# A change to a kernel

A Trainium2 kernel in Tile. Each change is traced through the code before it is run; then its result is given, and at the end why.

## The inputs

From the reference program:

~~~python
D_MODEL = 1024
BATCH = 1
SEQ = 256
DEPTH = 2
N_HEADS = 16
HEAD_DIM = D_MODEL // N_HEADS
CONV_WIDTH = 31
D_FF = ((8 * D_MODEL // 3) + 127) // 128 * 128
N_EXPERTS = 8
TOP_K = 2
Q_BLOCK = 128
EPS = 1e-6
N_A_LAYERS = (DEPTH + 1) // 2
N_B_LAYERS = DEPTH - N_A_LAYERS
N_DENSE = (DEPTH + 1) // 2
N_MOE = DEPTH // 2
FORGET_BIAS_MEAN = 2.0
DEPTH_2 = 1
HEAD_DIM_2 = 64
MIX_WIDTH = D_MODEL
ATT_HEADS = 8
GDN_HEADS = 8
ATT_WIDTH = ATT_HEADS * HEAD_DIM_2
GDN_WIDTH = GDN_HEADS * HEAD_DIM_2
MOBA_BLOCK = 256
MOBA_TOPK = 3
MOBA_QCHUNK = 32
GDN_CHUNK = 64
CONV_WIDTH_2 = 4
D_FF_2 = 4 * D_MODEL
REL_BUCKETS = 32
REL_MAX_EXACT = 16
REL_MAX_DIST = 128
IN_SIZES = [ATT_WIDTH, ATT_WIDTH, ATT_WIDTH, 3 * GDN_WIDTH, GDN_WIDTH, GDN_HEADS, GDN_HEADS]
IN_COLS = sum(IN_SIZES)
_drawn_inputs = setup_inputs
def setup_inputs(seed=0):
    out = dict(first_inputs(seed))
    for name, value in second_inputs(seed + 1).items():
        if name != "x":
            out[name + "_2"] = value
    return out
def setup_inputs(seed=0):
    import zlib
    import numpy as np
    out = dict(_drawn_inputs(seed))
    spreads = {}
    factors = {}
    for name, (base, spread) in spreads.items():
        noise = np.random.default_rng([zlib.crc32(name.encode()), seed]).standard_normal(out[name].shape)
        drawn = base * np.exp(spread * noise) if base else spread * noise
        out[name] = __import__('jax').numpy.asarray(drawn.astype(out[name].dtype))
    for name, factor in factors.items():
        out[name] = (out[name] * factor).astype(out[name].dtype)
    return out
~~~

## The kernel

This version passes the check below. Parts that the changes do not touch are left out, as marked.

~~~python
from contextlib import ExitStack
import concourse.bass as bass
import concourse.tile as tile
from concourse import mybir
from concourse._compat import with_exitstack
F32 = mybir.dt.float32
F32R = mybir.dt.float32r
I32 = mybir.dt.int32
AF = mybir.ActivationFunctionType
ALU = mybir.AluOpType
AX = mybir.AxisListType
P = 128
T = 256
D = 1024
KD = D // P
FF = 2816
FF2 = 4096
NE = 8
# ... lines 19 to 22 left out
SPAN = CW + 1 - 4 + T
# ... lines 24 to 27 left out
def _const_tables():
    import numpy as np
    p = np.arange(P)
    eye = np.eye(P, dtype=np.float32)
# ... lines 32 to 34 left out
    def put(name, a):
        nonlocal pos
        a = np.ascontiguousarray(a, dtype=np.float32).reshape(P, -1)
        cols[name] = (pos, pos + a.shape[1])
        parts.append(a)
        pos += a.shape[1]
    put("ident", eye)
    put("flip", eye[::-1])
# ... lines 43 to 46 left out
    put("causT", np.where(p[None, :] >= p[:, None], 0.0, NEG))
    put("iota", np.tile(1 + p[None, :], (P, 1)))
    ind = np.zeros((P, 8, 16))
    for b in range(8):
        ind[:64, b, 2 * b] = 1
        ind[64:, b, 2 * b + 1] = 1
    put("ind", ind)
    e = np.arange(NE)
    put("low", np.tile((e[None, :] < e[:, None]).reshape(1, 64), (P, 1)))
    put("qsc", np.where(p < 8, 0.125, 1.0)[:, None])
    put("eps", np.full((P, 1), EPS))
    nmain = pos
# ... lines 59 to 73 stand in the diff
    large = 16 + (np.log(np.maximum(dd, 1).astype(np.float32) / np.float32(16)) / np.float32(math.log(128 / 16))
                  * np.float32(16)).astype(np.int32)
    large = np.minimum(large, 31)
    bucket = np.where(dd < 16, dd, large)
    oh = np.zeros((32, 2, 384), np.float32)
    oh[:, 0] = (np.arange(32)[:, None] == bucket[None, :]) * (d >= 0)[None, :]
    oh[:8, 1] = np.where(d >= 0, 0.0, NEG)[None, :]
    sel = np.zeros((48, 8, P), np.float32)
    for b in range(8):
# ... lines 83 to 86 left out
    level = np.concatenate(lparts, axis=1)
    return main, cols, level, lv, oh.reshape(32, 768), sel.reshape(48, 8 * P)
_MAIN, _COLS, _LEVEL, _LV, _OH, _SEL = _const_tables()
@with_exitstack
def kernel_body(ctx: ExitStack, tc: tile.TileContext, ins: dict, out: bass.AP):
    nc = tc.nc
    pe, act, dve, pool = nc.tensor, nc.scalar, nc.vector, nc.gpsimd
    cpool = ctx.enter_context(tc.tile_pool(name="consts", bufs=1))
# ... lines 95 to 101 left out
    def nm(s):
        uid[0] += 1
        return f"{s}_{uid[0]}"
    def b4(s, dt=F32, cols=1024):
        return apool.tile([P, cols], dt, tag="b4", name=nm(s))
    def bank(s, tag="mm"):
        return psum.tile([P, 512], F32, tag=tag, name=nm(s))
    def wk(s, cols, dt=F32, rows=P):
        if cols <= 256:
            return kpool.tile([rows, cols], dt, tag="t1", name=nm(s), bufs=7)
        assert cols <= 518
        return kpool.tile([rows, cols], dt, tag="t2", name=nm(s), bufs=9)
    def sm(s, cols, rows=P, bufs=None):
        return spool.tile([rows, cols], F32, tag=s, name=nm(s), **({"bufs": bufs} if bufs else {}))
    def f(ap):
        return ap.bitcast(F32)
    def v3(t, n):
        return t.rearrange("p (a b) -> p a b", b=n)
    def mm(o, l, r, start, stop):
        pe.matmul(o, l, r, start=start, stop=stop, skip_group_check=True)
    def mm3(o, L, R, first, last):
        mm(o, L[0], R[0], first, False)
        mm(o, L[0], R[1], False, False)
        mm(o, L[1], R[0], False, last)
    def tt(o, a, b, op, eng=None):
        return (eng or dve).tensor_tensor(out=o, in0=a, in1=b, op=op)
    def stt(o, a, s, b, op0, op1, **kw):
        return dve.scalar_tensor_tensor(o, a, s, b, op0=op0, op1=op1, **kw)
# ... lines 130 to 133 left out
    def split(hi, lo, src, eng=None):
        act.activation(hi, src, AF.Copy)
        tt(lo, src, f(hi), ALU.subtract, eng)
# ... lines 137 to 140 left out
    for tb in range(2):
# ... lines 142 to 145 left out
    def C(name):
        a, b = _COLS[name]
        return cm[:, a:b]
    ident = C("ident")
# ... lines 150 to 162 left out
    def bc4(s, name):
        t = b4(s)
        late(lambda: bcast_load(t, ins["rows"][_ROWS.index(name):_ROWS.index(name) + 1, :], D))
        return t
# ... lines 167 to 177 left out
    def wraw(ap):
        raw = wpool.tile([P, 2048], F32, tag="raw", name=nm("raw"), bufs=RAW_BUFS)
        nc.sync.dma_start(raw, ap)
        return [raw[:, c:c + CV] for c in range(0, 2048, CV)]
# ... lines 182 to 186 left out
    def wload(ap, n, eng=None, raw=None, act_slots=False):
        raw = raw or wraw(ap)
        H, L = [], []
        for e, r in zip(eng if isinstance(eng, tuple) else (eng, eng), raw):
            if act_slots:
                hi, lo = b4("whi", F32R), b4("wlo", F32R)
            else:
                hi = wpool.tile([P, CV], F32R, tag="whi", name=nm("whi"), bufs=HL_BUFS)
                lo = wpool.tile([P, CV], F32R, tag="wlo", name=nm("wlo"), bufs=HL_BUFS)
            with ExitStack() as order:
                for i in hold:
                    order.enter_context(tc.issue_after(i))
                split(hi, lo, r, e)
            for j in range(0, CV, n):
                H.append(hi[:, j:j + n])
                L.append(lo[:, j:j + n])
        return H, L
    def wcols(w, c, eng=None):
        return wload(w[c], 256, eng)
    def wrows(w, c, eng=None):
        return wload(w[c], D, eng)
# ... lines 208 to 215 left out
        ps_ = [bank(tag)[:, :T] for _ in range(2)]
# ... lines 217 to 220 left out
    def lin_small(w, n, hT, R, scale=1.0):
# ... lines 222 to 226 left out
        ps_ = bank("psm")
# ... lines 228 to 233 left out
    def lin_tok(ps_, W, hT, n=256):
        for tb in range(2):
# ... lines 236 to 247 left out
    def new_acc():
        return [[bank("acc", "acc") for _ in range(2)] for _ in range(2)]
    def rsqrt_mean(ss, tb, scale=1.0 / D):
# ... lines 251 to 265 left out
    class Feed:
# ... lines 267 to 291 left out
        def take(self, key, make):
            w = self.pre.pop(key, make)
            return w() if callable(w) else w
# ... lines 295 to 322 left out
        def R(self, scale=1.0):
# ... lines 324 to 332 left out
        def R2(self, scale=1.0):
# ... lines 334 to 338 left out
        for tb in range(2):
# ... lines 340 to 349 left out
    def add_residual(acc, x, nxt):
        new = [b4("x") for _ in range(2)]
        def done(tb, nh):
# ... lines 353 to 357 left out
    def add_normed(acc, g, x, nxt):
        new = [b4("x") for _ in range(2)]
        mg = [b4("mg") for _ in range(2)]
        ss = [sm(f"pss{tb}", 2) for tb in range(2)]
        def done(tb, nh):
            c = slice(nh * 512, (nh + 1) * 512)
            square_sum(ss[tb][:, nh:nh + 1], acc[tb][nh])
            if nh == 0:
                ts(ss[tb][:, 0:1], ss[tb][:, 0:1], 1.0 / D, EPS, ALU.mult, ALU.add)
            else:
                sv, r = sm("psv", 1), sm(f"rstdp{tb}", 1)
                stt(sv, ss[tb][:, 1:2], 1.0 / D, ss[tb][:, 0:1], ALU.mult, ALU.add)
                pool.tensor_tensor(out=r, in0=sv, in1=mhalf, op=ALU.pow)
            tt(mg[tb][:, c], acc[tb][nh], g[:, c], ALU.mult)
            if nh == 0:
                return
            for h in range(2):
                c = slice(h * 512, (h + 1) * 512)
                stt(new[tb][:, c], mg[tb][:, c], r, x[tb][:, c], ALU.mult, ALU.add)
                if not nxt:
                    (nc.sync if h else nc.scalar).dma_start(out[tb * P:(tb + 1) * P, c], new[tb][:, c])
            if nxt and tb:
                for t in range(2):
                    for h in range(2):
                        nxt.piece(t, h, new[t])
        return new, done
    rsel = []
    def row_sel():
        if not rsel:
            rsel.append(cpool.tile([P, 16], F32R, name="rsel"))
            for r0 in range(0, P, 32):
                pool.tensor_copy(rsel[0][r0:r0 + 32], ident[0:32, 0:16])
        return rsel[0]
    def two_parts(src, n):
        t = wk("parts", T, F32R, rows=64)
        pool.tensor_copy(t[0:32], ident[0:32, P - 1:P].to_broadcast([32, T]))
        act.activation(t[0:n], src, AF.Copy)
        tt(t[32:32 + n], src, f(t[0:n]), ALU.subtract)
        return t[0:32 + n]
    def softplus_into(dst, y, n, rows=P):
        ab = sm("sp_a", n, rows, bufs=1)
        stt(ab, y, -1.0, y, ALU.mult, MX)
        e = sm("sp_e", n, rows, bufs=1)
        act.activation(e, ab, AF.Exp, scale=-1.0)
        z = sm("sp_z", n, rows, bufs=1)
        ts(z, e, 2.0, None, ALU.add)
# ... lines 404 to 409 left out
        for c in (15, 13, 11, 9, 7, 5, 3):
            stt(a, a, 1.0 / c, z2, ALU.add, ALU.mult)
        stt(a, a, 1.0, z, ALU.add, ALU.mult)
        m = sm("sp_m", n, rows, bufs=1)
        ts(m, y, 0.0, None, MX)
        stt(dst, a, 2.0, m, ALU.mult, ALU.add)
# ... lines 416 to 418 left out
    def mixer_consts(step):
        if step == 0:
            gfin[0] = bc4("gfin", "final_norm")
            ohn = mixc["ohn"] = apool.tile([32, 768], F32, tag="b4", name="ohn")
            late(lambda: pool.dma_start(ohn, ins["c_oh"]))
            mixc["rb"] = sm("rb", 8, 32, bufs=1)
            late(lambda: pool.dma_start(mixc["rb"], ins["rel_bias_2"]))
            mixc["lev"] = b4("lev")
            late(lambda: pool.dma_start(mixc["lev"][:, :_LEVEL.shape[1]], ins["c_level"]))
            mixc["hsel0"] = apool.tile([48, 8 * P], F32, tag="b4", name="hsel0")
            late(lambda: pool.dma_start(mixc["hsel0"], ins["c_sel"]))
        elif step == 1:
# ... lines 431 to 433 left out
            p1 = bank("rel")
            mm(p1[:8, :384], mixc["rb"], ohn[:, :384], True, True)
            r1 = wk("relrow", 384, rows=8)
            tt(r1, p1[:8, :384], ohn[:8, 384:768], ALU.add)
            scr = dpool.tile([8, 384], F32, name="relscr")
            pool.dma_start(scr, r1)
            sa = scr[:, :]
            mixc["tmp"] = [b4("reltmp") for _ in range(2)]
            for i in range(2):
                pool.dma_start(v3(mixc["tmp"][i], 256), bass.AP(tensor=sa.tensor, offset=sa.offset + i * 4 * 384,
                                                                ap=[[1, P], [384, 4], [1, 256]]))
        else:
            mixc["rel"] = [b4("relB") for _ in range(2)]
            for i in range(2):
                for c in range(2):
# ... lines 449 to 460 stand in the diff
            else:
                finish(acc, Wi, kt, False, done)
    dp = (dve, pool)
    W_IN_ENG = [dve] * 8
    CONV_DVE, CONV_PE = (0, 1, 2), (3, 4, 5, 6, 7)
    def conv_block(x, feed, nxt):
        hT = feed.views[0]
        w_in = ins["conv_w_in"]
        us = [b4("u", cols=2 * (CPAD + T)) for _ in range(4)]
# ... lines 470 to 474 left out
        co = [b4("co") for _ in range(2)]
# ... lines 476 to 478 left out
        nc.sync.dma_start(w4, ins["taps4"])
        eye = w4[:, 256:288][:, None, :].to_broadcast([P, 32, 32])
        def taps_dve(cb, j0=0, j1=CW):
            for j in range(j0, j1):
                if j:
                    stt(cv[cb], uv[cb][:, j + 1:j + 1 + T], dw(j, cb), cv[cb], ALU.mult, ALU.add)
                else:
                    ts(cv[cb], uv[cb][:, 1:1 + T], dw(0, cb), V("conv_b_dw", cb), ALU.mult, ALU.add)
        def shift(cb, scr):
            U = wpool.tile([P, 2048], F32, tag="raw", name=nm("ush"), bufs=RAW_BUFS)[:, :4 * SPAN]
            base = scr[:, cb % 2 * (CPAD + T):(cb % 2 + 1) * (CPAD + T)]
            row = 2 * (CPAD + T)
            for s_ in range(4):
                src = bass.AP(tensor=base.tensor, offset=base.offset + s_, ap=[[row, 32], [32 * row, 4], [1, SPAN]])
                pool.dma_start(v3(U[s_ * 32:(s_ + 1) * 32], SPAN), src)
            shifted[cb] = v3(U, SPAN)
        def taps_pe(cb):
# ... lines 496 to 500 left out
            act.activation(cv[cb], pc[:, :T], AF.Identity, bias=V("conv_b_dw", cb))
        for i in range(4):
            ps_ = [bank("pa"), bank("pg")]
            for j in range(2):
                lin_feat(ps_[j], feed.take(("in", 4 * j + i), lambda: wcols(w_in, 4 * j + i, W_IN_ENG[2 * i + j])), hT)
            for c in range(2):
                cb = 2 * i + c
                sg = kpool.tile([P, T], F32, tag="R", name=nm("sg"), bufs=2)
                sig = act.activation(sg, ps_[1][:, c * T:(c + 1) * T], AF.Sigmoid, bias=V("conv_b_in", 8 + cb))
                stt(uv[cb][:, CPAD:], ps_[0][:, c * T:(c + 1) * T], V("conv_b_in", cb), sg, ALU.add, ALU.mult)
            on_pe = [cb for cb in (2 * i, 2 * i + 1) if cb in CONV_PE]
            if on_pe:
                scr = dpool.tile([P, 2 * (CPAD + T)], F32, name=f"uscr{i}")
                pool.dma_start(scr, us[i])
                for cb in on_pe:
                    shift(cb, scr)
                    diag[cb] = b4("diag")
                    tt(v3(diag[cb], 32), eye, w4[:, cb * 32:(cb + 1) * 32][:, :, None].to_broadcast([P, 32, 32]), ALU.mult)
        hold[:] = [sig.ins]
# ... lines 520 to 526 left out
    def conv_tail(x, cv, co, s4, nxt):
# ... lines 528 to 541 left out
        pr = bank("plr")
        for tb in range(2):
# ... lines 544 to 554 left out
        for tb in range(2):
# ... lines 556 to 559 left out
        acc = new_acc()
        new, done = add_residual(acc, xb, nxt)
# ... lines 562 to 564 left out
    def ffn_block(x, feed, nxt):
        hT = feed.views[0]
        wg, wu, wd = ins["ffn_w_gate"], ins["ffn_w_up"], ins["ffn_w_down"]
        acc = new_acc()
        n = FF // 256
        new, done = add_residual(acc, x, nxt)
        pend = None
        def down(c, kt):
            W = wrows(wd, c)
# ... lines 574 to 579 left out
        for c in range(n):
# ... lines 581 to 593 left out
            pend = (c, [(hi[:, j * T:(j + 1) * T], lo[:, j * T:(j + 1) * T]) for j in range(2)])
        down(*pend)
        return new
    def att_scores(hp, qT, kT, add_bias, mask_of):
        res = []
        for j in range(2):
            h = 2 * hp + j
            s = slice(j * 64, (j + 1) * 64)
            ps_ = bank("sc")
            if add_bias:
                add_bias(ps_[:, 0:384], h)
            mm(ps_[:, 0:P], qT[s, 0:P], kT[s, 0:P], not add_bias, True)
            mm(ps_[:, P:P + T], qT[s, P:T], kT[s, :], not add_bias, True)
            sc = wk("sc", 384)
            mx = sm("mx", 2)
            m0, m1 = mask_of(h)
            dve.tensor_tensor_reduce(out=sc[:, 0:P], in0=ps_[:, 0:P], in1=m0, scale=1.0, scalar=-3.0e38,
                                     op0=ALU.add, op1=MX, accum_out=mx[:, 0:1])
            dve.tensor_tensor_reduce(out=sc[:, P:], in0=ps_[:, P:P + T], in1=m1, scale=1.0, scalar=-3.0e38,
                                     op0=ALU.add, op1=MX, accum_out=mx[:, 1:2])
            ts(mx, mx, -1.0, None, ALU.mult)
            se = sm("se", 2)
            act.activation(sc[:, 0:P], sc[:, 0:P], AF.Exp, bias=mx[:, 0:1], accum_out=se[:, 0:1])
            act.activation(sc[:, P:], sc[:, P:], AF.Exp, bias=mx[:, 1:2], accum_out=se[:, 1:2])
            dve.reciprocal(out=se, in_=se)
            ts(sc[:, 0:P], sc[:, 0:P], se[:, 0:1], None, ALU.mult)
            ts(sc[:, P:], sc[:, P:], se[:, 1:2], None, ALU.mult)
            res.append(sc)
        return res
    def att_values(hp, probs, vtok, ohi, olo):
        po = bank("po", "acc")
        pTs = []
        for j in range(2):
            pt = bank("pt")
            for i in range(3):
                pe.transpose(pt[:, i * P:(i + 1) * P], probs[j][:, i * P:(i + 1) * P], ident)
            pT = wk("pT", 384)
            act.activation(pT, pt[:, :384], AF.Copy)
            pTs.append(pT)
        for j in range(2):
            s = slice(j * 64, (j + 1) * 64)
            vc = slice((2 * hp + j) * 64, (2 * hp + j + 1) * 64)
            mm(po[s, 0:T], vtok[0][:, vc], pTs[j][:, 0:T], True, False)
            mm(po[s, P:T], vtok[1][:, vc], pTs[j][:, T:384], False, True)
        split(ohi, olo, po[:, :T])
    def forget_block(x, feed, nxt):
# ... lines 640 to 645 left out
        ohi, olo = hT_tiles("o")
        oT = hT_view(ohi, olo)
# ... lines 648 to 652 left out
        pend = {}
# ... lines 654 to 690 left out
        def v_chunk(i):
            ps_ = bank("pv")
            lin_tok(ps_, wcols(w_kvf, 4 + i), hkv)
            for tb in range(2):
                act.activation(vt[tb][:, i * 256:(i + 1) * 256], ps_[:, tb * 256:(tb + 1) * 256], AF.Copy,
                               scale=feed.rs[tb])
# ... lines 697 to 706 left out
        for step in "q0 s0 s1 q1 o0 v1 o1 s2 s3 k2 o2 q2 o3 v2 s4 s5 k3 o4 q3 o5 s6 s7 v3 o6 o7".split():
            {"k": k_chunk, "q": q_chunk, "v": v_chunk, "s": scores, "o": values}[step[0]](int(step[1]))
        acc = new_acc()
        new, done = add_residual(acc, x, nxt)
# ... lines 711 to 749 left out
    def moe_block(x, feed, nxt):
# ... lines 751 to 755 left out
        for tb in range(2):
# ... lines 757 to 763 left out
        g4, e4 = [t.rearrange("p (t a b) -> p t a b", t=2, a=NE) for t in (gt_, eq_)]
# ... lines 765 to 776 left out
        def one_hots(e):
            G = [wk("G", T, F32R) for _ in range(2)]
# ... lines 779 to 807 left out
        def scatter(acc, yhi, ylo, GT, gate, bk, after=None):
# ... lines 809 to 821 left out
        def overflow():
# ... lines 823 to 831 left out
            def run():
                most = nc.values_load(cint[0:1, 0:1], min_val=0, max_val=T, skip_runtime_bounds_check_because=
                                      "a count of at most 256 tokens, used in a comparison only")
                with tc.If(most > P):
# ... lines 836 to 842 left out
                    g2, xh, xl, wh, wl, mt = [b4("ov", F32R) for _ in range(6)]
                    wr, sg = b4("ovw"), b4("ovs")[:, 0:256]
                    pka = sm("pke", 4, bufs=1)
                    r2 = sm("rs2", 1, bufs=1)
                    p1, p2 = bank("ov"), bank("ov")
# ... lines 848 to 852 left out
                    with tc.For_i(0, NE) as ev:
# ... lines 854 to 858 left out
                        def half(w, c, h):
                            if w is moe_gu:
                                src = w[bass.ds(ev, 1)].rearrange("e c h p n -> (e c h) p n")[2 * c + h // 2]
                            else:
                                src = w[bass.ds(ev, 1)].rearrange("e c p n -> (e c) p n")[c]
# ... lines 864 to 918 left out
        pend = None
        start(0)
        for e in range(NE):
            for c in range(NCH):
                J = jobs[e]
                pgu = bank("pgu")
                for m in range(2):
                    W = feed.take((m, e, c), lambda: wload(moe_gu[e][c][m], 512))
                    for j in range(4):
                        k = 4 * m + j
                        mm3(pgu, (J["xg"][0][k], J["xg"][1][k]), (W[0][j], W[1][j]), k == 0, k == KD - 1)
                    if m == 0 and pend:
                        transposes(pend)
                sg = wk("msg", 256)
                gated(sg, pgu, J["r"])
                if pend:
                    down(pend)
                pend = dict(e=e, c=c, sg=sg)
                if (e, c) == (0, 0):
# ... lines 938 to 940 left out
                    for tb in range(2):
                        cc = slice(tb * NE, (tb + 1) * NE)
                        ts(nm1[:, tb:tb + 1], m8[:, tb * NE:tb * NE + 1], -1.0, None, ALU.mult)
                        act.activation(ex[:, cc], lg[:, cc], AF.Exp, bias=nm1[:, tb:tb + 1])
                        stt(gates[:, cc], ex[:, cc], 1.0, sel[:, cc], ALU.mult, ALU.mult, accum_out=den[:, tb:tb + 1])
# ... lines 946 to 955 left out
        transposes(pend)
        if nxt:
            nxt.load()
        down(pend)
        return x
    class FinalFeed(Feed):
# ... lines 962 to 967 left out
        def stat(self, tb, x):
# ... lines 969 to 976 left out
            r2 = rsqrt_mean(q, f"g{tb}")
            r = sm(f"rr{tb}", 1)
            tt(r, r1, r2, ALU.mult)
            self.xg[tb], self.r1[tb], self.rs[tb] = xg, r1, r
        def base(self):
            for tb in range(2):
                ts(self.xg[tb], self.xg[tb], self.r1[tb], None, ALU.mult)
            return self.xg
    def mixer_block(x, feed, nxt):
        hT = feed.views[0]
# ... lines 987 to 997 stand in the diff
        def gdn_chunk(i):
            ps_ = bank("pqkv")
            lin_feat(ps_, chunk(6 + i), hT)
            pad = wk("cpad", 2 * (T + 3))
            p3_ = pad.rearrange("p (c t) -> p c t", c=2)
            pool.memset(p3_[:, :, 0:3], 0.0)
            tt(p3_[:, :, 3:], v3(ps_, T), feed.R2(), ALU.mult)
            for c in range(2):
                cb = 2 * i + c
                o = qkv[i // 2][:, ((i % 2) * 2 + c) * T:((i % 2) * 2 + c + 1) * T]
                ts(o, p3_[:, c, 0:T], V("conv_w_2", cb), None, ALU.mult)
                for j in range(1, 4):
                    stt(o, p3_[:, c, j:j + T], V("conv_w_2", j * 12 + cb), o, ALU.mult, ALU.add)
            o = qkv[i // 2][:, (i % 2) * 512:(i % 2 + 1) * 512]
            act.activation(o, o, AF.Silu)
        def gate_chunk(i):
            ps_ = bank("pz")
            lin_feat(ps_, chunk(12 + i), hT)
            z = zs[:, i * 512:(i + 1) * 512]
            tt(v3(z, T), v3(ps_, T), feed.R2(), ALU.mult)
            act.activation(z, z, AF.Silu)
        def qk_chunk(m, i):
            ps_ = bank("paq")
            lin_feat(ps_, chunk(2 * m + i), hT)
            tt(v3((aq, ak)[m][:, i * 512:(i + 1) * 512], T), v3(ps_, T), feed.R2(1.0 if m else 0.125), ALU.mult)
        def v_chunk(i):
            ps_ = bank("pav")
            lin_tok(ps_, chunk(4 + i), hT)
# ... lines 1026 to 1034 stand in the diff
        for tb in range(2):
            pe.transpose(pab[:, tb * 16:(tb + 1) * 16], abT[:16, tb * P:(tb + 1) * P], ident[0:16, 0:16])
        ya = sm("ya", 16, bufs=1)
        beta = sm("beta", 16, bufs=1)
        pab3 = v3(pab[:, :32], 16)
        tt(v3(ya, 8), pab3[:, :, 0:8], dtb[:, None, :].to_broadcast([P, 2, 8]), ALU.add)
        act.activation(v3(beta, 8), pab3[:, :, 8:16], AF.Sigmoid)
        gg = sm("gg", 16, bufs=1)
        softplus_into(gg, ya, 16)
# ... lines 1044 to 1052 stand in the diff
        mm(pg[:, 16:24], C("ones"), gg[:, 0:8], True, True)
        mm(pg[:8, 256:384], gg[:, 0:8], C("tri"), True, True)
        mm(pg[:8, 384:512], gg[:, 8:16], C("tri"), True, True)
        ngc = sm("ngc", 16, bufs=1)
        ts(ngc, pg[:, 0:16], -1.0, None, ALU.mult)
# ... lines 1058 to 1071 stand in the diff
                b = i * 4 + c
                mm(pn[:16, :T], v3(C("ind"), 16)[:, b, :], sqs[i][:, c * T:(c + 1) * T], b == 0, b == 7)
        rn = wk("rn", T, rows=16)
        act.activation(rn, pn[:16, :T], AF.Sqrt, bias=C("eps")[:16])
# ... lines 1076 to 1082 stand in the diff
                for cc in range(2):
                    b = i * 4 + c + cc
# ... lines 1085 to 1220 stand in the diff
        for b in range(4):
            mm(pn2[:8, :T], v3(C("ind"), 16)[:, b, 0:8], osq[:, b * T:(b + 1) * T], b == 0, b == 3)
        rn2 = wk("rn2", T, rows=8)
        act.activation(rn2, pn2[:8, :T], AF.Sqrt, scale=1.0 / 64, bias=C("eps")[:8])
# ... lines 1225 to 1244 stand in the diff
        return bass.AP(tensor=a.tensor, offset=a.offset, ap=[a.ap[0], [2 * P, 2], [1, P]])
    def mlp_block(x, feed, nxt):
        hT = feed.views[0]
        gp = bc4("gpost", "post_mlp_norm_2")
        wu, wd = ins["w_up_2"], ins["w_down_2"]
        acc = new_acc()
        n = FF2 // 256
        new, done = add_normed(acc, gp, x, nxt)
        pend = None
        def down(c, kt):
            W = wrows(wd, c)
            if nxt and c == n - 1:
                nxt.load()
            if c < n - 1:
                lin_rows(acc, W, kt, c == 0)
            else:
                finish(acc, W, kt, False, done)
        for c in range(n):
            Wu = feed.take(("u", c), lambda: wcols(wu, c))
            rl = wk("fsg", 512)
            if c == 0:
                for nb, pu in enumerate(lin_first("pu", Wu, hT)):
                    stt(rl[:, nb * T:(nb + 1) * T], pu, 0.0, feed.R(), MX, ALU.mult)
            else:
                pu = bank("pu")
                lin_feat(pu, Wu, hT)
                stt(v3(rl, T), v3(pu, T), 0.0, feed.R2(), MX, ALU.mult)
            tt(rl, rl, rl, ALU.mult, pool)
            hi = wk("fhi", 512, F32R)
            lo = wk("flo", 512, F32R)
            split(hi, lo, rl)
            if pend:
                down(*pend)
            pend = (c, [(hi[:, j * T:(j + 1) * T], lo[:, j * T:(j + 1) * T]) for j in range(2)])
        down(*pend)
        return new
    def feed_of(st):
        fd = {"A": lambda: Feed(gain_of("mix_norm")), "B": lambda: Feed(gain_of("ffn_norm")),
              "C": lambda: Feed(gain_of("kv_norm"), gain_of("mix_norm", KD)), "D": RouteFeed,
              "F": FinalFeed, "G": lambda: Feed(gain_of("pre_mlp_norm_2"))}[st]()
        if st == "A":
            fd.early = {("in", 0): lambda: wcols(ins["conv_w_in"], 0)}
        elif st == "D":
            for i, (m, c) in enumerate(MOE_EARLY):
                ap, n = (moe_d[0][c], D) if m == 2 else (moe_gu[0][c][m], 512)
                key = ("d" if m == 2 else m, 0, c)
                if i < MOE_HL:
                    fd.early[key] = lambda ap=ap, n=n: wload(ap, n)
                else:
                    def later(ap=ap, n=n):
                        raw = wraw_act(ap)
                        return lambda: wload(None, n, None, raw)
# ... lines 1297 to 1304 stand in the diff
              ("G", mlp_block)]
    x, feed = xs, feed_of("A")
    feed.load()
    load_rest()
    feed.whole(x)
    for i, (st, fn) in enumerate(blocks):
        nxt = feed_of(blocks[i + 1][0]) if i + 1 < len(blocks) else None
        x = fn(x, feed, nxt)
        feed = nxt
# ... lines 1314 to 1321 left out
_ROWS = ["conv_b_out", "final_norm", "post_mix_norm_2", "post_mlp_norm_2"]
_SMALL = {"b_f": (0, 16), "router_b": (16, 8), "dt_bias_2": (24, 8), "A_log_2": (32, 8)}
def _lay_out(inputs):
# ... lines 1325 to 1331 left out
    def rows(w):
        lead, n = w.shape[:-2], w.shape[-2] // 256
        return np.moveaxis(w.reshape(lead + (n, 2, P, D)), -3, -2).reshape(lead + (n, P, 2048))
# ... lines 1335 to 1344 left out
    taps4 = np.concatenate([taps4.reshape(P, 256), np.tile(np.eye(32, dtype=np.float32), (4, 1))], axis=1)
    for n, k in _VECS:
        v = g[n].reshape(-1, P) if n != "gdn_norm_w_2" else np.tile(g[n].reshape(1, 64), (1, 2))
        assert v.shape[0] == k
        vec.append(v.T)
    r = np.stack([g[n].reshape(-1) for n in _ROWS])
    smalls = np.concatenate([g[n].reshape(1, -1) for n in _SMALL], axis=1)
    w_in_2 = g["w_in_2"][0]
    feeds = dict(
        x=g["x"][0], vecs=np.concatenate(vec, axis=1), rows=r, smalls=smalls, taps4=taps4, c_main=_MAIN, c_level=_LEVEL, c_oh=_OH, c_sel=_SEL,
        rel_bias_2=g["rel_bias_2"].T, router_w=thin(g["router_w"][0]), w_f=padded(g["w_kvf"][:, 2 * D:]),
        w_ab_2=padded(w_in_2[:, 3584:]), w_kvf=cols(g["w_kvf"][:, :2 * D]), w_in_2=cols(w_in_2[:, :3584]),
        conv_w_in=cols(g["conv_w_in"][0]), w_q=cols(g["w_q"][0]), ffn_w_gate=cols(g["ffn_w_gate"][0]),
        ffn_w_up=cols(g["ffn_w_up"][0]), w_up_2=cols(g["w_up_2"][0]), moe_w_gu=pairs(g["moe_w_gate"][0], g["moe_w_up"][0]),
        conv_w_out=rows(g["conv_w_out"][0]), w_o=rows(g["w_o"][0]),
        ffn_w_down=rows(g["ffn_w_down"][0]), moe_w_down=rows(g["moe_w_down"][0]), w_out_2=rows(g["w_out_2"][0]),
        w_down_2=rows(g["w_down_2"][0]))
    return {k: np.ascontiguousarray(v) for k, v in feeds.items()}
_OUT = ((T, D), "float32")
# ... lines 1364 to 1379 left out
~~~

## The check

Each version is built for the chip and then run in the instruction-level simulator with its race detector on. The run must end, and the outputs must be finite and agree with the reference within bounds. A version can fail by a data race, a semaphore race, a deadlock, NaN or inf, wrong values, a read of memory that it has not written, or a refusal by the build. The simulator fills memory that was never written with NaN and refuses most reads of bytes that still belong to an earlier tile. Tile gives a tile its slot at its first write; tiles of one tag take their slots in the order in which the code first writes them, while other ready work may be reordered; a deadlock over slots is found when the kernel is built.

## Change 1, to the kernel above

~~~diff
--- before.py
+++ after.py
@@ -59,15 +59,12 @@
     lv = {}
     lpos = 0
     lparts = []
-    for s in (1, 2, 4, 8, 16, 32, 64):
-        m = ((p[:, None] // (2 * s)) == (p[None, :] // (2 * s))) & ((p[:, None] // s) % 2 == 0) & (
-            (p[None, :] // s) % 2 == 1)
-        for nm, a in ((("m", s), m), (("mT", s), m.T)):
-            if nm[0] == "m" and s > 1:
-                continue
-            lv[nm] = (lpos, lpos + P)
-            lparts.append(a.astype(np.float32))
-            lpos += P
+    rw, cl = (p % 64)[:, None], np.arange(64)[None, :]
+    for key, a in [("eye", rw == cl)] + [(s, (rw // (2 * s) == cl // (2 * s)) & ((cl // s) % 2 == 0) & ((rw // s) % 2 == 1))
+                                         for s in (1, 2, 4, 8, 16, 32)]:
+        lv[key] = (lpos, lpos + 64)
+        lparts.append(a.astype(np.float32))
+        lpos += 64
     d = 255 - np.arange(384)
     dd = np.maximum(d, 0)
     import math
@@ -449,12 +446,12 @@
                     p2 = bank("rel")
                     mm(p2, C("flip"), mixc["tmp"][i][:, c * 512:(c + 1) * 512], True, True)
                     act.activation(mixc["rel"][i][:, c * 512:(c + 1) * 512], p2, AF.Copy)
-    def rows_all(acc, W, hT, done, nxt, ahead=()):
+    def rows_all(acc, W, hT, done, nxt, ahead=(), begin=0):
         ahead = list(ahead)
-        for i in range(4):
+        for i in range(begin, 4):
             kt = [(hT[0][2 * i + j], hT[1][2 * i + j]) for j in range(2)]
             Wi = ahead.pop(0) if ahead else W(i)
-            if nxt and i == (0 if nxt.soon else 3):
+            if nxt and i == (begin if nxt.soon else 3):
                 nxt.load()
             if i < 3:
                 lin_rows(acc, Wi, kt, i == 0)
@@ -987,11 +984,11 @@
         x = feed.base()
         w = ins["w_in_2"]
         relB, lev, hsel = mixc["rel"], mixc["lev"], mixc["hsel"]
-        def LV(*key):
+        def LV(key, n):
             a, b = _LV[key]
-            return lev[:, a:b]
+            return lev[:, None, a:b].to_broadcast([P, n, 64])
         def chunk(i):
-            return feed.take(("w", i), lambda: wcols(w, i, (dve, pool)))
+            return feed.take(("w", i), lambda: wcols(w, i, dve))
         qkv = [b4("qkv") for _ in range(3)]
         zs = b4("zs")
         aq, ak, av = b4("aq"), b4("ak"), b4("av")
@@ -1026,9 +1023,21 @@
             for tb in range(2):
                 act.activation(av[:, tb * 512 + i * 256:tb * 512 + (i + 1) * 256], ps_[:, tb * 256:(tb + 1) * 256], AF.Copy,
                                scale=feed.rs[tb])
-        gdn_chunk(2)
+        ohi, olo = [b4("ohi", F32R)], [b4("olo", F32R)]
+        def mask_of(h):
+            t = relB[h // 4][:, (h % 4) * T:(h % 4 + 1) * T]
+            return t[:, P:T], t
+        pend = []
+        def att_step(hp):
+            if hp < 4:
+                pend.append((hp, att_scores(hp, aq[:, hp * T:(hp + 1) * T], ak[:, hp * T:(hp + 1) * T], None, mask_of)))
+            if hp > 0:
+                h_, pr = pend.pop(0)
+                o = slice(h_ * T, (h_ + 1) * T)
+                att_values(h_, pr, [av[:, 0:512], av[:, 512:1024]], ohi[0][:, o], olo[0][:, o])
+        qk_chunk(0, 0)
         abT = lin_small(ins["w_ab_2"], 16, hT, feed.R)
-        qk_chunk(0, 0)
+        qk_chunk(1, 0)
         dtb = bc_small("dt_bias_2")
         alog = bc_small("A_log_2")
         pab = bank("pab")
@@ -1044,9 +1053,8 @@
         ea = sm("ea", NH2, bufs=1)
         act.activation(ea, alog, AF.Exp)
         stt(v3(gg, 8), v3(gg, 8), -1.0, ea[:, None, :].to_broadcast([P, 2, 8]), ALU.mult, ALU.mult)
-        gdn_chunk(3)
-        qk_chunk(1, 0)
-        gdn_chunk(0)
+        gdn_chunk(2)
+        v_chunk(0)
         pg = bank("pgc")
         for tb in range(2):
             mm(pg[:, tb * 8:(tb + 1) * 8], C("tri"), gg[:, tb * 8:(tb + 1) * 8], True, True)
@@ -1058,14 +1066,20 @@
         rem = sm("rem", 8, bufs=1)
         tt(rem, pg[:, 16:24], ngc[:, 0:8], ALU.add)
         gcT = two_parts(pg[:8, 256:512], 8)
-        v_chunk(0)
+        att_step(0)
+        gdn_chunk(3)
+        att_step(1)
+        qk_chunk(0, 1)
+        gdn_chunk(0)
+        qk_chunk(1, 1)
+        att_step(2)
         gdn_chunk(1)
-        gate_chunk(0)
-        gdn_chunk(4)
+        v_chunk(1)
+        att_step(3)
         sqs = [b4("gsq") for _ in range(2)]
         for i in range(2):
             act.activation(sqs[i], qkv[i], AF.Square)
-        gdn_chunk(5)
+        gdn_chunk(4)
         pn = bank("pn")
         for i in range(2):
             for c in range(4):
@@ -1076,7 +1090,8 @@
         dve.reciprocal(out=rn, in_=rn)
         ts(rn, rn, C("qsc")[:16], None, ALU.mult)
         rn = two_parts(rn, 16)
-        gate_chunk(1)
+        gdn_chunk(5)
+        att_step(4)
         for i in range(2):
             for c in range(0, 4, 2):
                 ps_ = bank("pbc")
@@ -1085,136 +1100,185 @@
                     mm(ps_[:, cc * T:(cc + 1) * T], hsel[0:48, b * P:(b + 1) * P], rn, True, True)
                 tt(qkv[i][:, c * T:(c + 2) * T], qkv[i][:, c * T:(c + 2) * T], ps_, ALU.mult)
         qk = qkv
-        ohi, olo = [b4("ohi", F32R)], [b4("olo", F32R)]
-        def mask_of(h):
-            t = relB[h // 4][:, (h % 4) * T:(h % 4 + 1) * T]
-            return t[:, P:T], t
-        pend = []
-        def att_step(hp):
-            if hp < 4:
-                pend.append((hp, att_scores(hp, aq[:, hp * T:(hp + 1) * T], ak[:, hp * T:(hp + 1) * T], None, mask_of)))
-            if hp > 0:
-                h_, pr = pend.pop(0)
-                o = slice(h_ * T, (h_ + 1) * T)
-                att_values(h_, pr, [av[:, 0:512], av[:, 512:1024]], ohi[0][:, o], olo[0][:, o])
-        NT = [b4("NT") for _ in range(3)]
-        AT = [b4("AT") for _ in range(3)]
-        def gdn_scores(h):
-            s = slice((h % 2) * 64, (h % 2 + 1) * 64)
-            hc = slice(h * P, (h + 1) * P)
-            c0 = (h // 2) * T
-            qTh = qk[0][s, c0:c0 + T]
-            kTh = qk[1][s, c0:c0 + T]
+        N0 = [b4("N0") for _ in range(4)]
+        N2 = [b4("N2") for _ in range(2)]
+        def part(h, w):
+            if w < 4:
+                o = h % 2 * 512 + w * P
+                return N0[h // 2][:, o:o + P]
+            o = h % 4 * 256 + (w - 4) * P
+            return N2[h // 4][:, o:o + P]
+        def diagonal(b, h):
+            return part(h, 4 * b)
+        def gdn_scores(hp):
+            c0 = hp * T
             pb = bank("pdec")
-            mm(pb[:, :T], row_sel()[0:40, h:h + 1].to_broadcast([40, P]), gcT, True, True)
-            dc = wk("dc", 384)
-            tt(bass_pair(dc), v3(pb[:, :T], P), C("causT")[:, None, :].to_broadcast([P, 2, P]), ALU.add)
-            act.activation(dc[:, 0:P], dc[:, 0:P], AF.Exp, bias=ngc[:, h:h + 1])
-            act.activation(dc[:, P:T], pb[:, P:T], AF.Exp, bias=rem[:, h:h + 1])
-            act.activation(dc[:, T:384], dc[:, T:384], AF.Exp, bias=ngc[:, 8 + h:9 + h])
-            p1, p2 = bank("ps1"), bank("ps2")
-            mm(p1[:, 0:T], kTh[:, 0:P], kTh, True, True)
-            mm(p1[:, T:512], kTh[:, 0:P], qTh, True, True)
-            mm(p2[:, 0:P], kTh[:, P:T], kTh[:, P:T], True, True)
-            mm(p2[:, P:T], kTh[:, P:T], qTh[:, P:T], True, True)
-            for tl, o1, o2 in ((NT, 0, 0), (AT, T, P)):
-                for part in range(2):
-                    stt(tl[part][:, hc], p1[:, o1 + part * P:o1 + (part + 1) * P], beta[:, h:h + 1],
-                        dc[:, part * P:(part + 1) * P], ALU.mult, ALU.mult)
-                stt(tl[2][:, hc], p2[:, o2:o2 + P], beta[:, 8 + h:9 + h], dc[:, T:384], ALU.mult, ALU.mult)
+            p1, p2 = [bank("ps1") for _ in range(2)], [bank("ps2", "acc") for _ in range(2)]
+            for j in range(2):
+                h = 2 * hp + j
+                mm(pb[:, j * T:(j + 1) * T], row_sel()[0:40, h:h + 1].to_broadcast([40, P]), gcT, True, True)
+            kq = [[t[j * 64:(j + 1) * 64, c0:c0 + T] for t in (qk[1], qk[0])] for j in range(2)]
+            for w in range(2):
+                for j in range(2):
+                    mm(p1[j][:, w * T:(w + 1) * T], kq[j][0][:, 0:P], kq[j][w], True, True)
+            for w in range(2):
+                for j in range(2):
+                    mm(p2[j][:, w * P:(w + 1) * P], kq[j][0][:, P:T], kq[j][w][:, P:T], True, True)
+            for j in range(2):
+                h = 2 * hp + j
+                pj = pb[:, j * T:(j + 1) * T]
+                dc = wk("dc", 384)
+                tt(bass_pair(dc), v3(pj, P), C("causT")[:, None, :].to_broadcast([P, 2, P]), ALU.add)
+                act.activation(dc[:, 0:P], dc[:, 0:P], AF.Exp, bias=ngc[:, h:h + 1])
+                act.activation(dc[:, P:T], pj[:, P:T], AF.Exp, bias=rem[:, h:h + 1])
+                act.activation(dc[:, T:384], dc[:, T:384], AF.Exp, bias=ngc[:, 8 + h:9 + h])
+                o = h % 2 * 512
+                stt(v3(N0[h // 2][:, o:o + 512], T), v3(p1[j], T), beta[:, h:h + 1], dc[:, None, 0:T].to_broadcast([P, 2, T]),
+                    ALU.mult, ALU.mult)
+                o = h % 4 * 256
+                stt(v3(N2[h // 4][:, o:o + 256], P), v3(p2[j][:, :T], P), beta[:, 8 + h:9 + h],
+                    dc[:, None, T:384].to_broadcast([P, 2, P]), ALU.mult, ALU.mult)
+        W, V_, WX = b4("Wi"), b4("Vi"), b4("Wx")
+        groups = [(b, g) for g in range(2) for b in range(2)]
+        halves = [slice(0, 64), slice(64, P)]
+        def cols_of(b, g):
+            o = (b * 8 + g * 4) * 64
+            return slice(o, o + 256)
+        def flip_blocks(ps_, src):
+            for i in range(4):
+                for d in halves:
+                    mm(ps_[d, i * 64:(i + 1) * 64], src(i)[d], ident[d, d], True, True)
+        def first_level(g):
+            for b in range(2):
+                cs = cols_of(b, g)
+                pt_ = bank("pi")
+                for i in range(4):
+                    for d in halves:
+                        mm(pt_[d, i * 64:(i + 1) * 64], diagonal(b, g * 4 + i)[d, d], ident[d, d], True, True)
+                tt(v3(V_[:, cs], 64), v3(pt_[:, :256], 64), LV(1, 4), ALU.mult)
+                tt(v3(V_[:, cs], 64), LV("eye", 4), v3(V_[:, cs], 64), ALU.subtract)
+            to_w(g)
+        def to_w(g):
+            for b in range(2):
+                cs = cols_of(b, g)
+                pt_ = bank("pi")
+                flip_blocks(pt_, lambda i: V_[:, cs.start + i * 64:cs.start + (i + 1) * 64])
+                act.activation(W[:, cs], pt_[:, :256], AF.Copy)
+        def level(g, s_):
+            Ys = []
+            for b in range(2):
+                cs = cols_of(b, g)
+                py = bank("pi")
+                for i in range(4):
+                    c = slice(cs.start + i * 64, cs.start + (i + 1) * 64)
+                    for d in halves:
+                        mm(py[d, i * 64:(i + 1) * 64], diagonal(b, g * 4 + i)[d, d], V_[d, c], True, True)
+                Y = wk("Y", 256)
+                tt(v3(Y, 64), v3(py[:, :256], 64), LV(s_, 4), ALU.mult)
+                Ys.append(Y)
+            for b, Y in zip(range(2), Ys):
+                cs = cols_of(b, g)
+                pz_ = bank("pi")
+                for i in range(4):
+                    c = slice(cs.start + i * 64, cs.start + (i + 1) * 64)
+                    for d in halves:
+                        mm(pz_[d, i * 64:(i + 1) * 64], W[d, c], Y[d, i * 64:(i + 1) * 64], True, True)
+                tt(V_[:, cs], V_[:, cs], pz_[:, :256], ALU.subtract)
+            to_w(g)
+        def couple(g):
+            Ys = []
+            for b in range(2):
+                cs = cols_of(b, g)
+                py = bank("pi")
+                for i in range(4):
+                    c = slice(cs.start + i * 64, cs.start + (i + 1) * 64)
+                    mm(py[64:, i * 64:(i + 1) * 64], diagonal(b, g * 4 + i)[0:64, 64:], V_[0:64, c], True, True)
+                Y = wk("Y", 256)
+                act.activation(Y[64:], py[64:, :256], AF.Copy)
+                Ys.append(Y)
+            for b, Y in zip(range(2), Ys):
+                cs = cols_of(b, g)
+                pz_ = bank("pi")
+                for i in range(4):
+                    c = slice(cs.start + i * 64, cs.start + (i + 1) * 64)
+                    mm(pz_[:64, i * 64:(i + 1) * 64], Y[64:, i * 64:(i + 1) * 64], W[64:, c], True, True)
+                act.activation(WX[:64, cs], pz_[:64, :256], AF.Copy, scale=-1.0)
+        gv = b4("gv")
         def v_tokens():
             for tb in range(2):
                 ps_ = bank("pvt")
                 for c in range(4):
                     pe.transpose(ps_[:, c * P:(c + 1) * P], qkv[2][:, c * T + tb * P:c * T + (tb + 1) * P], ident)
                 act.activation(gv[:, tb * 512:(tb + 1) * 512], ps_, AF.Copy)
-        Wt = [b4("Wi") for _ in range(2)]
-        Vt = [b4("Vi") for _ in range(2)]
-        groups = [(b, slice(g * 512, (g + 1) * 512)) for g in range(2) for b in range(2)]
-        idb = ident[:, None, :].to_broadcast([P, 4, P])
-        def mask4(*key):
-            return LV(*key)[:, None, :].to_broadcast([P, 4, P])
-        def blk4(ps_, lhs, rhs):
-            for i in range(4):
-                c = slice(i * P, (i + 1) * P)
-                mm(ps_[:, c], lhs[:, c], rhs[:, c], True, True)
-        def first_level(g):
-            for b in range(2):
-                cs = slice(g * 512, (g + 1) * 512)
-                N = NT[2 * b][:, cs]
-                pt_ = bank("pi", "acc")
-                for i in range(4):
-                    c = slice(i * P, (i + 1) * P)
-                    pe.transpose(pt_[:, c], N[:, c], ident)
-                tt(v3(Vt[b][:, cs], P), v3(pt_, P), mask4("mT", 1), ALU.mult)
-                tt(v3(Vt[b][:, cs], P), idb, v3(Vt[b][:, cs], P), ALU.subtract)
-                tt(v3(Wt[b][:, cs], P), v3(N, P), mask4("m", 1), ALU.mult, pool)
-                tt(v3(Wt[b][:, cs], P), idb, v3(Wt[b][:, cs], P), ALU.subtract, pool)
-        gv = b4("gv")
-        for step in "q1 g0 a0 k1 a1 g1 v1 t0 g2 a2 g3 g4 b0 a3 g5 a4 g6 g7 b1".split():
-            {"a": att_step, "g": gdn_scores, "q": lambda i: qk_chunk(0, i), "k": lambda i: qk_chunk(1, i), "v": v_chunk,
-             "t": lambda i: v_tokens(), "b": first_level}[step[0]](int(step[1]))
-        raws = [wraw(ins["w_out_2"][i]) for i in range(4)]
-        ahead = [wload(None, D, pool, raws.pop(0)) for i in range(2)]
-        for s_ in (2, 4, 8, 16, 32):
-            Ys = []
-            for b, cs in groups:
-                py = bank("pi", "acc")
-                blk4(py, NT[2 * b][:, cs], Vt[b][:, cs])
-                Y = wk("Y", 512)
-                tt(v3(Y, P), v3(py, P), mask4("mT", s_), ALU.mult)
-                Ys.append(Y)
-            for (b, cs), Y in zip(groups, Ys):
-                pz_ = bank("pi", "acc")
-                blk4(pz_, Wt[b][:, cs], Y)
-                tt(Vt[b][:, cs], Vt[b][:, cs], pz_, ALU.subtract)
-            for b, cs in groups:
-                pt_ = bank("pi", "acc")
-                for i in range(4):
-                    c = slice(cs.start + i * P, cs.start + (i + 1) * P)
-                    pe.transpose(pt_[:, i * P:(i + 1) * P], Vt[b][:, c], ident)
-                act.activation(Wt[b][:, cs], pt_, AF.Copy)
-        Ys = []
-        for b, cs in groups:
-            py = bank("pi", "acc")
-            N4, V4 = v3(NT[2 * b][:, cs], P), v3(Vt[b][:, cs], P)
-            for i in range(4):
-                mm(py[64:, i * 64:(i + 1) * 64], N4[:, i, 64:], V4[:, i, :64], True, True)
-            Y = wk("Y", 256)
-            act.activation(Y[64:], py[64:, :256], AF.Copy)
-            Ys.append(Y)
-        for (b, cs), Y in zip(groups, Ys):
-            pz_ = bank("pi", "acc")
-            W4 = v3(Wt[b][:, cs], P)
-            for i in range(4):
-                mm(pz_[:64, i * 64:(i + 1) * 64], Y[64:, i * 64:(i + 1) * 64], W4[64:, i, 64:], True, True)
-            act.activation(W4[:64, :, 64:], v3(pz_[:64, :256], 64), AF.Copy, scale=-1.0)
-        def apply(Wb, rhs):
+        gdn_scores(0)
+        gate_chunk(0)
+        gdn_scores(1)
+        first_level(0)
+        gate_chunk(1)
+        gdn_scores(2)
+        level(0, 2)
+        gdn_scores(3)
+        first_level(1)
+        level(0, 4)
+        level(1, 2)
+        v_tokens()
+        gp = bc4("gpost", "post_mix_norm_2")
+        acc = new_acc()
+        new, done = add_normed(acc, gp, x, nxt)
+        oh = [v3(ohi[0], T)[:, k, :] for k in range(4)]
+        ol = [v3(olo[0], T)[:, k, :] for k in range(4)]
+        w_out = [wrows(ins["w_out_2"], i, dve) for i in range(2)]
+        def out_rows(i, tb):
+            s = slice(tb * P, (tb + 1) * P)
+            for j in range(2):
+                k = 2 * i + j
+                for nh in range(2):
+                    c = slice(nh * 512, (nh + 1) * 512)
+                    mm3(acc[tb][nh], (oh[k][:, s], ol[k][:, s]), (w_out[i][0][j][:, c], w_out[i][1][j][:, c]), k == 0, False)
+        level(0, 8)
+        out_rows(0, 0)
+        level(1, 4)
+        level(0, 16)
+        out_rows(0, 1)
+        level(1, 8)
+        level(0, 32)
+        out_rows(1, 0)
+        level(1, 16)
+        couple(0)
+        level(1, 32)
+        couple(1)
+        def apply(b, rhs):
             ps_ = bank("pu")
             for h in range(NH2):
-                mm(ps_[:, h * 64:(h + 1) * 64], Wb[:, h * P:(h + 1) * P], rhs[:, h * 64:(h + 1) * 64], True, True)
+                o = slice(h * 64, (h + 1) * 64)
+                c = slice((b * 8 + h) * 64, (b * 8 + h + 1) * 64)
+                mm(ps_[0:64, o], W[0:64, c], rhs[0:64, o], True, True)
+                mm(ps_[64:, o], W[64:, c], rhs[64:, o], True, False)
+                mm(ps_[64:, o], WX[0:64, c], rhs[0:64, o], False, True)
             u = wk("gu", 512)
             act.activation(u, ps_, AF.Copy)
             return u
-        u1 = apply(Wt[0], gv[:, 0:512])
+        u1 = apply(0, gv[:, 0:512])
         ps_ = bank("pm21")
         for h in range(NH2):
-            mm(ps_[:, h * 64:(h + 1) * 64], NT[1][:, h * P:(h + 1) * P], u1[:, h * 64:(h + 1) * 64], True, True)
+            mm(ps_[:, h * 64:(h + 1) * 64], part(h, 1), u1[:, h * 64:(h + 1) * 64], True, True)
+        out_rows(1, 1)
         r2 = wk("gu", 512)
         tt(r2, gv[:, 512:1024], ps_, ALU.subtract)
-        u2 = apply(Wt[1], r2)
+        u2 = apply(1, r2)
         og = b4("og")
         osq = b4("osq")
         for b in range(4):
-            po = bank("pog", "acc")
-            for j in range(2):
-                h = 2 * b + j
-                s = slice(j * 64, (j + 1) * 64)
-                hc = slice(h * P, (h + 1) * P)
-                uc = slice(h * 64, (h + 1) * 64)
-                mm(po[s, 0:P], u1[:, uc], AT[0][:, hc], True, True)
-                mm(po[s, P:T], u1[:, uc], AT[1][:, hc], True, False)
-                mm(po[s, P:T], u2[:, uc], AT[2][:, hc], False, True)
+            po = bank("pog")
+            for w in range(3):
+                for j in range(2):
+                    h = 2 * b + j
+                    s = slice(j * 64, (j + 1) * 64)
+                    uc = slice(h * 64, (h + 1) * 64)
+                    if w < 2:
+                        mm(po[s, w * P:(w + 1) * P], u1[:, uc], part(h, 2 + w), True, w == 0)
+                    else:
+                        mm(po[s, P:T], u2[:, uc], part(h, 5), False, True)
             act.activation(osq[:, b * T:(b + 1) * T], po[:, :T], AF.Square)
             dve.tensor_copy(og[:, b * T:(b + 1) * T], po[:, :T])
         pn2 = bank("pn2")
@@ -1225,20 +1289,17 @@
         dve.reciprocal(out=rn2, in_=rn2)
         rn2 = two_parts(rn2, 8)
         nwc = V("gdn_norm_w_2", 0)
+        ohi.append(b4("ohi", F32R))
+        olo.append(b4("olo", F32R))
         for b in range(4):
             pb = bank("pob")
             mm(pb[:, :T], hsel[0:40, b * P:(b + 1) * P], rn2, True, True)
             c = slice(b * T, (b + 1) * T)
             stt(og[:, c], og[:, c], nwc, pb[:, :T], ALU.mult, ALU.mult)
             tt(og[:, c], og[:, c], zs[:, c], ALU.mult)
-        ohi.append(b4("ohi", F32R))
-        olo.append(b4("olo", F32R))
-        split(ohi[1], olo[1], og)
+            split(ohi[1][:, c], olo[1][:, c], og[:, c])
         oT = hT_view(ohi, olo)
-        gp = bc4("gpost", "post_mix_norm_2")
-        acc = new_acc()
-        new, done = add_normed(acc, gp, x, nxt)
-        rows_all(acc, lambda i: wload(None, D, None, raws.pop(0)) if raws else wrows(ins["w_out_2"], i), oT, done, nxt, ahead)
+        rows_all(acc, lambda i: wrows(ins["w_out_2"], i, dve), oT, done, nxt, begin=2)
         return new
     def bass_pair(dc):
         a = dc[:, 0:P]
@@ -1297,8 +1358,8 @@
                     fd.early[key] = later
         else:
             for key, w, c in {"B": (("g", "ffn_w_gate", 0), ("u", "ffn_w_up", 0)), "C": (("k", "w_kvf", 0),),
-                              "F": (("w", "w_in_2", 8),), "G": (("u", "w_up_2", 0),)}[st]:
-                fd.early[key, c] = lambda w=w, c=c: wload(ins[w][c], 256, (dve, pool) if st == "F" else None, None, fd.soon)
+                              "F": (("w", "w_in_2", 0),), "G": (("u", "w_up_2", 0),)}[st]:
+                fd.early[key, c] = lambda w=w, c=c: wload(ins[w][c], 256, None, None, fd.soon)
         fd.soon = st == "G"
         return fd
     blocks = [("A", conv_block), ("B", ffn_block), ("C", forget_block), ("D", moe_block), ("F", mixer_block),
~~~

### Trace

1. Hunks in order.
- 59: level masks become [P,64]: "eye" and s=1..32, keyed on `p % 64`; `_LEVEL` has 7×64 = 448 columns.
- 449: `rows_all` gains `begin`.
- 987: `LV(key, n)` broadcasts to [P,n,64]; `chunk` splits on dve alone.
- 1026 to 1076: attention helpers move up; chunk and `att_step` calls are reordered ("mm", "acc", t1, t2, b4).
- 1085: `N0`, `N2` replace NT, AT; `gdn_scores` works per head pair; the inversion uses 64-blocks in `W`, `V_`, `WX` with "pi" banks on tag "mm"; `acc` opens early; `apply` and `po` are rewritten.
- 1225: per-block `split`; `rows_all(begin=2)`.
- 1297: the early weight for "F" is chunk 0.

2. Order of chunks. Is anything read early? `qk_chunk(0,0)` takes `chunk(0)`, matching the early key ("w",0). `att_step(0)` and `att_step(1)` read aq, ak columns 0:512, written by `qk_chunk(0,0)` and `(1,0)`. Values for hp 0, 1 use av columns 0:256, from `v_chunk(0)`. `att_step(2)` follows `qk_chunk(0,1)`, `(1,1)`; values for hp=2 run in `att_step(3)`, after `v_chunk(1)`. `sqs` follows `gdn_chunk` 0..3. `v_tokens` follows chunks 4, 5; `zs` is filled before the last loop. Every read has its writer ahead.

3. Masks and `part`. 448 columns fit `lev`. `p1[j]` holds K0·K(0:256), then K0·Q(0:256), so w=0..3 are NT0, NT1, AT0, AT1; `N2` holds NT2, AT2 at w=4, 5. `diagonal(1,h)` = `part(h,4)` = NT2. `level(0,2)` needs heads 0..3 (`gdn_scores` 0, 1), `first_level(1)` heads 4..7, both issued earlier. `cols_of(1,1)` = 768:1024, and `apply` uses (8+h)*64, the same columns. `W` and `V_` are written on all 128 partitions, `WX` on 0:64 and read only on 0:64. Levels 2..32 then `couple` run in order for each g.

4. Accumulators. `out_rows` sets `start` at k=0 for each `acc[tb][nh]`; k=2, 3 and `rows_all` i=2 add with `i == 0` false. `ps2` banks on "acc" are finished before `new_acc()`. No later "acc" tile appears in the mixer before `finish`, since `po` and the "pi" banks moved to "mm". The flags are sound.

5. Slots. Live "mm" banks in `gdn_scores`: pb, p1[0], p1[1], three. `w_out` holds 4 whi and 4 wlo tiles until `out_rows(0,1)`, and 2 of each until `out_rows(1,1)`; no other `wload` falls between. The `bufs` of "mm", b4 and `HL_BUFS` are in lines left out, so no deadlock finding is formed.

6. Row tiles in `gdn_scores`. j=0 reads partitions 0:64 and j=1 reads 64:128; they write `p1[j]`, `p2[j]`, separate tiles. No shared bank here.

7. `first_level`, `flip_blocks`, `level`. `mm(pt_[d, ...], diagonal(...)[d, d], ident[d, d])`: d=0:64 is tile (0,0) writing quadrants 0-1; d=64:128 is tile (64,64) writing quadrants 2-3. Two row tiles share one bank, on disjoint quadrants. The Trainium skill, "PSUM — Partial Sum Buffer", quotes AWS that different row tiles cannot use one bank at the same time, while the measured collision is per bank × quadrant. This is a suspicion that the printed lines neither close nor prove. In `couple`, each bank is written from one row tile only (0:64 into `py[64:]`, 64:128 into `pz_[:64]`).

8. `apply`, by hand, bank "pu".
- h=0: A `mm(ps_[0:64, 0:64], W[0:64,c], rhs[0:64], True, True)`, rows 0:64, quadrants 0-1.
- B `mm(ps_[64:, 0:64], W[64:,c], rhs[64:], True, False)`, rows 64:128, quadrants 2-3.
- C `mm(ps_[64:, 0:64], WX[0:64,c], rhs[0:64], False, True)`, rows 0:64, quadrants 2-3.
Written-bits: B clears quadrants 2-3 and sets columns 0:64, C adds. For h=3, B clears bits of finished heads only; h=7 likewise at 448:512. Values: `WX` = −(Yᵀ·W11), applied as lhsT to `rhs[0:64]`, equals the old upper-right block of Wt. The arithmetic holds.
Ordering: B and C are adjacent TensorE writes from row tiles 64 and 0 into the same bank, quadrants and columns. The Trainium skill, "TensorE: Matmul & The Clock Gate", states that matmuls start and end in program order but that different row groups run concurrently, starting a few ns apart. Tile gives two TensorE instructions queue order only, so no wait stands between B and C. The PSUM page records that two such writes into one bank × quadrant collide. C of head h and B of head h+1 repeat the pair. The old code used one K=128 matmul. This is a bank conflict, on every h.

9. The `po` loop, b=0. w=0: `po[0:64,0:128]` and `po[64:,0:128]`, start and stop. w=1: `po[s,128:256]` start, clearing only its own quadrants; w=2 adds onto 128:256, whose bits are still set, because j=0 and j=1 own different quadrants. All operands span 128 rows. Correct for b=0..3.

10. Operands. Each new DVE op has at most one PSUM tensor input: `tt(v3(V_), v3(pt_), LV(1,4))`, `stt(N0, p1, beta, dc)`, `tt(V_, V_, pz_)`. The pool ops on Wt are removed, and no pool op touches PSUM. `act.activation(WX[:64], pz_[:64])` reads written partitions. The broadcast `dc[:, None, 0:T]` is a [P,2,256] zero-step view. `split(ohi[1][:, c], ...)` covers 0:1024 over b=0..3 before `rows_all` reads k=4..7. `nxt.load()` now fires at i=2 for "G", whose early load uses b4 slots.

11. Weighing. Layout, flags and values trace correctly. The certain fault is step 8: B and C in `apply` write one bank × quadrant from two row tiles with no semaphore, on every schedule. The half-and-half writes of step 7 come earlier and may be reported first as the same class. A slot deadlock depends on unseen counts and ranks below. The forecast is a PSUM bank conflict.

Verdict before the run: it fails with a data race (chance of passing: 14 in 100).

### Result

The version failed with a data race.

~~~text
PsumBankConflict: PSUM bank conflict (core 0): PE WRITE(pu_2991_15048) and the earlier PE WRITE(pu_2991_15048) both use PSUM bank 7, partitions 64-95, and nothing orders them: the earlier instruction is PE instruction #7932 and engine PE is only synchronized with PE instructions through #7919. PSUM collision: two Tensor Engine matmuls from different row tiles (stationary operands at SBUF partitions 64 and 0, tiling mode 64x64) write the same PSUM bank quadrant (partitions 64-127 and 64-127) without ordering. The PE array runs different row tiles of one tiling mode concurrently; on trn2 this is NRT error 1004 (PSUM_COLLISION) at 4 or more fp32 columns per matmul and silently wrong sums at 1-2 columns.
Prior Instruction I-15050 :  PE Matmult out=[dt.float32@pu_2991_15048_set+32768:[[512, 64], [1, 64]]] in=[dt.float32@gv_2827_13973_set+65536:[[1024, 64], [1, 64]], dt.float32@Wi_2824_13970_set+65536:[[1024, 64], [1, 64]]] start_tensor_calc=True stop_tensor_calc=False tile_size=(64, 64) tile_position=(64, 64) 
Current Instruction I-15051 :  PE Matmult out=[dt.float32@pu_2991_15048_set+32768:[[512, 64], [1, 64]]] in=[dt.float32@gv_2827_13973_set:[[1024, 64], [1, 64]], dt.float32@Wx_2826_13972_set:[[1024, 64], [1, 64]]] start_tensor_calc=False stop_tensor_calc=True tile_size=(64, 64) tile_position=(0, 64) 
~~~

## Trying a fix

Step 8 found this: I-15050 at tile_position (64, 64) is its B, I-15051 at (0, 64) its C, both into `pu_2991_15048`, bank 7. A repair needs one row tile per quadrant; stacking both stationary halves in `WX` gives that without another bank or add.

~~~diff
--- before.py
+++ after.py
@@ -1204,4 +1204,5 @@
                     mm(pz_[:64, i * 64:(i + 1) * 64], Y[64:, i * 64:(i + 1) * 64], W[64:, c], True, True)
                 act.activation(WX[:64, cs], pz_[:64, :256], AF.Copy, scale=-1.0)
+                act.activation(WX[64:, cs], W[64:, cs], AF.Copy)
         gv = b4("gv")
         def v_tokens():
@@ -1254,6 +1255,5 @@
                 c = slice((b * 8 + h) * 64, (b * 8 + h + 1) * 64)
                 mm(ps_[0:64, o], W[0:64, c], rhs[0:64, o], True, True)
-                mm(ps_[64:, o], W[64:, c], rhs[64:, o], True, False)
-                mm(ps_[64:, o], WX[0:64, c], rhs[0:64, o], False, True)
+                mm(ps_[64:, o], WX[:, c], rhs[:, o], True, True)
             u = wk("gu", 512)
             act.activation(u, ps_, AF.Copy)
~~~

One matmul over 128 rows now writes `ps_[64:]`; the remaining 64-row matmul writes only `ps_[0:64]`, so no quadrant is shared. `couple(g)` follows the last `to_w(g)`, so the copied half is final, and all of `WX` is written. No tile is added. The risk left is a later fault that the early stop hid, or the detector's view of the two tiling modes in one bank; both look smaller than the chance of a pass. Chance of passing: 85 in 100.

The patched version passed the check.

The run confirms that no unordered pair of writes is left in `apply`, and that the values agree; it was not run on a chip. The patch is a cure: one matmul adds both products inside the array. It gives up the 64-row split of the lower half in `apply` only, and adds four copies into `WX[64:]`. One row tile per quadrant was a choice and not a need: a wait between B and C, and between C and the B of the next head, would also order the writes. The half-and-half writes of step 7 stay as they were.

## Why change 1 failed

Two TensorE writes from different row tiles of one tiling mode can run at the same time and collide when they reach one bank × quadrant, and queue order does not keep them apart. The rule is the one that step 8 takes from the PSUM page. Before the change, a single 128-row matmul per head wrote these partitions, so there was no second row tile. Each write has 64 fp32 columns, and for 4 or more the message gives NRT error 1004 on trn2. The writes of `for d in halves` share a bank but no quadrant: the check accepts them, and the measured rule does not reach them.

The trace in hindsight. Step 8 decided it, and its count of row tiles and quadrants holds. One count in step 2 is short: "use av columns 0:256" should read 0:256 and 512:768; `v_chunk(0)` writes both ranges, so the conclusion stands. The doubt of steps 7 and 11 is settled for the check: the half-and-half writes run earlier, were not reported, and remain in the patched version. Step 5 rested on left-out `bufs` counts and said so; the kernel was built, so Tile found no slot deadlock.

To carry over. When a change splits one 128-row matmul into 64-row pieces that accumulate into the same PSUM partitions, compare the start partitions of the operands: pieces from different row tiles of one tiling mode that write one bank × quadrant, whether they accumulate or not, are not kept apart by the TensorE queue, and need a wait or an explicit drain between them, another bank or quadrant, or a single row tile.
